# Earlier gate-1 modulation rows inside the second modulation sweep, and router matmuls moved one trip later

A Trainium2 kernel in raw Bass, reviewed for correctness before it was run.

## The reference

~~~python
import jax, jax.numpy as jnp
from jax import lax
import numpy as np
D_MODEL = 1024
BATCH = 1
SEQ = 128
DEPTH = 1
DEC_BATCH = 1
DEC_SEQ = 512
PAST_LEN = 256
GRID_W = 64
NA_HEADS = 8
HEAD_DIM = 64
NA_WIDTH = NA_HEADS * HEAD_DIM
WIN_ROWS = 8
WIN_COLS = 16
POOL_WINDOWS = (2, 4, 8, 16)
N_POOL_GROUPS = 4
POOL_GROUP_DIM = 128
POOL_WIDTH = N_POOL_GROUPS * POOL_GROUP_DIM
POOL_OUT_DIM = D_MODEL // N_POOL_GROUPS
N_EXPERTS = 16
CAPACITY_FACTOR = 2
D_EXPERT = 2752
N_MOD = 6
Q_BLOCK = 128
IN_WIDTH = 3 * NA_WIDTH + POOL_WIDTH + 2 * D_MODEL
EPS = 1e-6
NEG_INF = -1e30
kernel_name = "hybrid_na_pool_ecmoe_diffusion_step"
def rms_norm(x, g):
    x32 = x.astype(jnp.float32)
    y = x32 * lax.rsqrt(jnp.mean(x32 * x32, axis=-1, keepdims=True) + EPS)
    return (y * g.astype(jnp.float32)).astype(x.dtype)
def ada_mod(cond, w_ada, b_ada):
    m = jax.nn.silu(cond) @ w_ada + b_ada
    return jnp.split(m[:, None, :], N_MOD, axis=-1)
def mixer_projections(h, w_in, q_g, k_g):
    B, L, _ = h.shape
    p = h @ w_in
    cuts = [NA_WIDTH, 2 * NA_WIDTH, 3 * NA_WIDTH, 3 * NA_WIDTH + POOL_WIDTH,
            3 * NA_WIDTH + POOL_WIDTH + D_MODEL]
    q, k, v, u, ga, gb = jnp.split(p, cuts, axis=-1)
    q = rms_norm(q.reshape(B, L, NA_HEADS, HEAD_DIM), q_g)
    k = rms_norm(k.reshape(B, L, NA_HEADS, HEAD_DIM), k_g)
    v = v.reshape(B, L, NA_HEADS, HEAD_DIM)
    return q, k, v, u, ga, gb
def context_attention(q, k, v):
    B, L, H, dh = q.shape
    nblk = L // Q_BLOCK
    qb = q.reshape(B, nblk, Q_BLOCK, H, dh).transpose(1, 0, 2, 3, 4)
    def one_block(qblk):
        s = jnp.einsum('bqhd,bkhd->bhqk', qblk, k).astype(jnp.float32) * (HEAD_DIM ** -0.5)
        p = jax.nn.softmax(s, axis=-1)
        return jnp.einsum('bhqk,bkhd->bqhd', p.astype(v.dtype), v)
    o = lax.map(one_block, qb)
    return o.transpose(1, 0, 2, 3, 4).reshape(B, L, H * dh)
def latent_neighbourhood_attention(q, k, v, k_ctx, v_ctx, rpb):
    B, L, H, dh = q.shape
    rows = L // GRID_W
    kr = min(WIN_ROWS, rows)
    r = jnp.arange(rows)
    row_start = jnp.clip(r - kr // 2, 0, rows - kr)
    row_idx = row_start[:, None] + jnp.arange(kr)[None, :]
    qg = q.reshape(B, rows, GRID_W, H, dh)
    kg = k.reshape(B, rows, GRID_W, H, dh)[:, row_idx]
    vg = v.reshape(B, rows, GRID_W, H, dh)[:, row_idx]
    col = jnp.arange(GRID_W)
    col_start = jnp.clip(col - WIN_COLS // 2, 0, GRID_W - WIN_COLS)
    in_win = (col[None, :] >= col_start[:, None]) & (col[None, :] < col_start[:, None] + WIN_COLS)
    ro_idx = row_idx - r[:, None] + (WIN_ROWS - 1)
    co_idx = jnp.clip(col[None, :] - col[:, None], -(WIN_COLS - 1), WIN_COLS - 1) + (WIN_COLS - 1)
    bias = rpb[:, ro_idx[:, None, :, None], co_idx[None, :, None, :]].astype(jnp.float32)
    scale = HEAD_DIM ** -0.5
    s_loc = jnp.einsum('brqhd,brkwhd->bhrqkw', qg, kg).astype(jnp.float32) * scale + bias[None]
    s_loc = jnp.where(in_win[:, None, :], s_loc, NEG_INF)
    s_ctx = jnp.einsum('brqhd,bchd->bhrqc', qg, k_ctx).astype(jnp.float32) * scale
    n_loc = kr * GRID_W
    s = jnp.concatenate([s_loc.reshape(B, H, rows, GRID_W, n_loc), s_ctx], axis=-1)
    p = jax.nn.softmax(s, axis=-1)
    p_loc = p[..., :n_loc].reshape(B, H, rows, GRID_W, kr, GRID_W).astype(v.dtype)
    p_ctx = p[..., n_loc:].astype(v.dtype)
    o = (jnp.einsum('bhrqkw,brkwhd->brqhd', p_loc, vg)
         + jnp.einsum('bhrqc,bchd->brqhd', p_ctx, v_ctx))
    return o.reshape(B, L, H * dh)
def multiscale_pool(u, w_pool, pool_scale):
    B, L, _ = u.shape
    u32 = u.astype(jnp.float32).reshape(B, L, N_POOL_GROUPS, POOL_GROUP_DIM)
    cs = jnp.concatenate([jnp.zeros((B, 1, N_POOL_GROUPS, POOL_GROUP_DIM), jnp.float32),
                          jnp.cumsum(u32, axis=1)], axis=1)
    t = jnp.arange(L)[:, None]
    w = jnp.array(POOL_WINDOWS, jnp.int32)[None, :]
    lo = jnp.clip(t - w // 2, 0, L)
    hi = jnp.clip(t + w - w // 2, 0, L)
    gid = jnp.arange(N_POOL_GROUPS)[None, :]
    sums = cs[:, hi, gid] - cs[:, lo, gid]
    cnt = (hi - lo).astype(jnp.float32)[None, :, :, None]
    pooled = (sums / cnt - u32).astype(u.dtype)
    out = jnp.einsum('blgc,gcd->blgd', pooled, w_pool).reshape(B, L, D_MODEL)
    return out * pool_scale
def expert_choice_ffn(h, w_router, w_gate, w_up, w_down):
    B, L, D = h.shape
    n = B * L
    xt = h.reshape(n, D)
    aff = jax.nn.softmax((xt @ w_router).astype(jnp.float32), axis=-1)
    cap = max(1, (CAPACITY_FACTOR * n) // N_EXPERTS)
    g, idx = lax.top_k(aff.T, cap)
    xe = xt[idx]
    a = jnp.einsum('ecd,edf->ecf', xe, w_gate)
    b = jnp.einsum('ecd,edf->ecf', xe, w_up)
    ye = jnp.einsum('ecf,efd->ecd', jax.nn.silu(a) * b, w_down) * g[..., None].astype(h.dtype)
    out = jnp.zeros((n, D), h.dtype).at[idx.reshape(-1)].add(ye.reshape(-1, D))
    return out.reshape(B, L, D)
def trunk_layer(x, cond, p, k_ctx=None, v_ctx=None):
    sh1, sc1, g1, sh2, sc2, g2 = ada_mod(cond, p['w_ada'], p['b_ada'])
    h = rms_norm(x, p['norm1']) * (1 + sc1) + sh1
    q, k, v, u, ga, gb = mixer_projections(h, p['w_in'], p['q_g'], p['k_g'])
    if k_ctx is None:
        att = context_attention(q, k, v)
    else:
        att = latent_neighbourhood_attention(q, k, v, k_ctx, v_ctx, p['rpb'])
    o_a = att @ p['w_att_proj']
    o_b = multiscale_pool(u, p['w_pool'], p['pool_scale'])
    merged = jax.nn.sigmoid(ga) * o_a + jax.nn.sigmoid(gb) * o_b
    x = x + g1 * (merged @ p['w_out'])
    h = rms_norm(x, p['norm2']) * (1 + sc2) + sh2
    x = x + g2 * expert_choice_ffn(h, p['w_router'], p['w_gate_e'], p['w_up_e'], p['w_down_e'])
    return x, k, v
def setup_inputs(seed: int = 0) -> dict:
    key = jax.random.key(seed)
    ks = jax.random.split(key, 24)
    def nrm(k, shape, s):
        return jax.random.normal(k, shape, jnp.float32) * s
    return {
        'x_prompt': nrm(ks[0], (BATCH, SEQ, D_MODEL), 1.0),
        'x_sample': nrm(ks[1], (DEC_BATCH, DEC_SEQ, D_MODEL), 1.0),
        'cache_k': nrm(ks[2], (DEC_BATCH, DEPTH, PAST_LEN, NA_HEADS, HEAD_DIM), 1.0),
        'cache_v': nrm(ks[3], (DEC_BATCH, DEPTH, PAST_LEN, NA_HEADS, HEAD_DIM), 1.0),
        'c': nrm(ks[4], (DEC_BATCH, D_MODEL), 1.0),
        'c_ctx': nrm(ks[5], (D_MODEL,), 1.0),
        'norm1_g': 1.0 + nrm(ks[6], (DEPTH, D_MODEL), 0.02),
        'norm2_g': 1.0 + nrm(ks[7], (DEPTH, D_MODEL), 0.02),
        'w_ada': nrm(ks[8], (DEPTH, D_MODEL, N_MOD * D_MODEL), 0.5 * D_MODEL ** -0.5),
        'b_ada': nrm(ks[9], (DEPTH, N_MOD * D_MODEL), 0.02),
        'w_in': nrm(ks[10], (DEPTH, D_MODEL, IN_WIDTH), D_MODEL ** -0.5),
        'q_norm_g': 1.0 + nrm(ks[11], (DEPTH, HEAD_DIM), 0.02),
        'k_norm_g': 1.0 + nrm(ks[12], (DEPTH, HEAD_DIM), 0.02),
        'rpb': nrm(ks[13], (DEPTH, NA_HEADS, 2 * WIN_ROWS - 1, 2 * WIN_COLS - 1), 0.1),
        'w_att_proj': nrm(ks[14], (DEPTH, NA_WIDTH, D_MODEL), NA_WIDTH ** -0.5),
        'w_pool': nrm(ks[15], (DEPTH, N_POOL_GROUPS, POOL_GROUP_DIM, POOL_OUT_DIM), POOL_GROUP_DIM ** -0.5),
        'pool_scale': 1.0 + nrm(ks[16], (DEPTH, D_MODEL), 0.02),
        'w_out': nrm(ks[17], (DEPTH, D_MODEL, D_MODEL), D_MODEL ** -0.5),
        'w_router': nrm(ks[18], (DEPTH, D_MODEL, N_EXPERTS), D_MODEL ** -0.5),
        'w_gate_e': nrm(ks[19], (DEPTH, N_EXPERTS, D_MODEL, D_EXPERT), D_MODEL ** -0.5),
        'w_up_e': nrm(ks[20], (DEPTH, N_EXPERTS, D_MODEL, D_EXPERT), D_MODEL ** -0.5),
        'w_down_e': nrm(ks[21], (DEPTH, N_EXPERTS, D_EXPERT, D_MODEL), D_EXPERT ** -0.5),
    }
def reference(x_prompt, x_sample, cache_k, cache_v, c, c_ctx, norm1_g, norm2_g, w_ada, b_ada,
              w_in, q_norm_g, k_norm_g, rpb, w_att_proj, w_pool, pool_scale, w_out,
              w_router, w_gate_e, w_up_e, w_down_e):
    params = []
    for layer in range(DEPTH):
        params.append({
            'norm1': norm1_g[layer], 'norm2': norm2_g[layer],
            'w_ada': w_ada[layer], 'b_ada': b_ada[layer], 'w_in': w_in[layer],
            'q_g': q_norm_g[layer], 'k_g': k_norm_g[layer], 'rpb': rpb[layer],
            'w_att_proj': w_att_proj[layer], 'w_pool': w_pool[layer],
            'pool_scale': pool_scale[layer], 'w_out': w_out[layer],
            'w_router': w_router[layer], 'w_gate_e': w_gate_e[layer],
            'w_up_e': w_up_e[layer], 'w_down_e': w_down_e[layer],
        })
    y_prompt = x_prompt
    k_states, v_states = [], []
    for layer in range(DEPTH):
        y_prompt, k_l, v_l = trunk_layer(y_prompt, c_ctx[None, :], params[layer])
        k_states.append(k_l)
        v_states.append(v_l)
    state_k_ctx = jnp.stack(k_states, axis=1)
    state_v_ctx = jnp.stack(v_states, axis=1)
    y_sample = x_sample
    for layer in range(DEPTH):
        y_sample, _, _ = trunk_layer(y_sample, c, params[layer], cache_k[:, layer], cache_v[:, layer])
    return (y_prompt, y_sample, state_k_ctx, state_v_ctx)
_drawn_inputs = setup_inputs
def setup_inputs(seed=0):
    import zlib
    import numpy as np
    out = dict(_drawn_inputs(seed))
    spreads = {}
    factors = {'cache_k': 5.817,
     'cache_v': 4.794,
     'norm1_g': 2.865,
     'norm2_g': 8.0,
     'q_norm_g': 8.0,
     'k_norm_g': 3.116,
     'rpb': 200.0,
     'pool_scale': 8.0}
    for name, (base, spread) in spreads.items():
        noise = np.random.default_rng([zlib.crc32(name.encode()), seed]).standard_normal(out[name].shape)
        drawn = base * np.exp(spread * noise) if base else spread * noise
        out[name] = __import__('jax').numpy.asarray(drawn.astype(out[name].dtype))
    for name, factor in factors.items():
        out[name] = (out[name] * factor).astype(out[name].dtype)
    return out
~~~

## The kernel before

This version passed the check below.

Parts that the change does not touch are left out, as marked.

~~~python
from contextlib import ExitStack
import numpy as np
import concourse.bass as bass
from concourse import mybir
D = 1024
KD = D // 128
LAT, CTX = 512, 128
TOK = LAT + CTX
NT = TOK // 128
GRID_W, GRID_R = 64, 8
H, DH = 8, 64
PAST = 256
NE = 16
F = 2752
CAP_L, CAP_C = 2 * LAT // NE, 2 * CTX // NE
SLOTS = CAP_L + CAP_C
FC = 512
NCH = -(-F // FC)
NFB = -(-F // 128)
RING = 6
SLOT = KD * 512
PIECE = SLOT // 2
WBUF = 3
STREAM = 3
EPS = 1e-6
UNITS = 4 * H
WINDOW_BASE = (0, 8, 24, 32)
BIAS_VARIANT = (0, 1, 1, 2)
POOL_HALO = 8
ADA1 = [("ada", n) for n in range(4)]
QKV = [("in", 1), ("in", 0), ("in", 2)]
GATES = [("in", n) for n in range(3, 8)]
ADA2 = [("ada", n) for n in range(4, 12)]
TAIL = [("att", 0), ("out", 0), ("out", 1)]
CHUNKS = ADA1 + QKV + GATES + ADA2 + TAIL
C_QKV, C_GATES, C_ADA2, C_TAIL = 4, 7, 12, 20
USES = [len([i for i in range(len(CHUNKS)) if i % STREAM == s]) if s < STREAM else 0 for s in range(RING)]
def start(c):
    return 0 if c == 0 else F - (NCH - c) * FC
def width(c):
    return start(c + 1) - start(c) if c + 1 < NCH else FC
def fblocks(c):
    w = width(c)
    n = 128 if w % 128 == 0 else w // 2
    return [(f, n) for f in range(0, w, n)]
ORDER = [("gate", 0), ("up", 0)]
for _c in range(1, NCH):
    ORDER += [("gate", _c), ("up", _c), ("down", _c - 1)]
ORDER += [("down", NCH - 1)]
PIECES = []
for _j, (_kind, _c) in enumerate(ORDER):
    if _kind == "down":
        _n = len(fblocks(_c))
        PIECES += [(_j, _kind, _c, b, 2) for b in range(0, _n, 2)]
    elif width(_c) * KD <= PIECE:
        PIECES += [(_j, _kind, _c, 0, KD)]
    else:
        PIECES += [(_j, _kind, _c, b, KD // 2) for b in (0, KD // 2)]
NP = len(PIECES)
assert NP % WBUF == 0 and len(ORDER) % RING == 0
FIRST = {p[1:3]: min(i for i, q in enumerate(PIECES) if q[1:3] == p[1:3]) for p in PIECES}
LAST = {p[1:3]: max(i for i, q in enumerate(PIECES) if q[1:3] == p[1:3]) for p in PIECES}
SCALE_AT = 1
SCATTER_AT = 4
def step_kernel(nc, a, out):
    f32, f32r, u32 = mybir.dt.float32, mybir.dt.float32r, mybir.dt.uint32
    ALU = mybir.AluOpType
    ACT = mybir.ActivationFunctionType
    AX = mybir.AxisListType.X
# ... lines 70 to 80 left out
    NR = H * 15 * 31
    with ExitStack() as ctx:
# ... lines 83 to 89 left out
        def sem(name):
            return ctx.enter_context(nc.semaphore(name))
        rpb_pad = nc.dram_tensor("rpb_pad", [1, NR + 32], f32, kind="Internal").ap()
        xn_rows = nc.dram_tensor("xn_rows", [TOK, D], f32, kind="Internal").ap()
# ... lines 94 to 131 left out
        def at(buf, start, *shape):
# ... lines 133 to 135 left out
            v = buf[:, start:start + n]
            if len(shape) == 2:
                return v.rearrange("p (a b) -> p a b", b=shape[1])
            if len(shape) == 3:
                return v.rearrange("p (a b c) -> p a b c", b=shape[1], c=shape[2])
            return v
# ... lines 142 to 149 left out
        att = [at(mixer, 26624, 512), at(mixer, 35840, 512)]
        k_state = at(mixer, 26624, H, DH)
        attT = at(mixer, 27136, 4, TOK)
        k_past = at(mixer, 27136, 2, 512)
        bias = at(mixer, 29696, 3 * H, 32, GRID_R)
        gbT = at(mixer, 12288, KD, TOK)
        pooledT = at(mixer, 17408, 4, TOK)
        u_lat = at(mixer, 19968, 4, LAT + 2 * POOL_HALO)
        u_ctx = at(mixer, 22080, 4, CTX + 2 * POOL_HALO)
        win = [at(mixer, 22656, LAT + 2 * POOL_HALO), at(mixer, 23184, LAT + 2 * POOL_HALO)]
        w_pool = at(mixer, 24576, 4, 256)
        gate1_row = at(mixer, 29696, 2, D)
        gaT = at(mixer, 31744, KD, TOK)
        rows = misc[0:90, 3072:3200]
        xn = [at(misc, 0, D), at(misc, 1024, D)]
        squares = [at(misc, 2048, 512), at(misc, 2560, 512)]
        normed = [at(misc, 3072, 512), at(misc, 3584, 512)]
        probs = [at(misc, 0, 512), at(misc, 512, 512)]
        mod_row = at(misc, 2048, 2, 512)
        q_apart = misc[:, 2048:4096].rearrange("p (b o h n) -> p b o h n", b=2, o=2, h=4)
        probsT = [at(misc, 1024, 512), at(misc, 1536, 512)]
        diag = at(misc, 2048, 4, 128)
        diag2 = [at(misc, 2048, 4, 128), at(misc, 2560, 4, 128)]
        gated = at(misc, 0, D)
        h2T = at(misc, 1024, KD, 128)
        square_junk = at(misc, 2048, D)
        mask = at(misc, 4096, 3, 32)
        pool_fix = at(misc, 4192, 4, 2, 8)
        ones = at(misc, 4256, 128)
        slot_sets = at(misc, 4384, 2, SLOTS)
        condT = at(misc, 4544, 2, KD)
        sigT = at(misc, 4560, 2 * KD)
        gT = at(misc, 4576, 1, 2)
        kg_row = at(mixer, 36352, DH)
        w_router = at(hT_all.rearrange("p k t -> p (k t)"), 0, KD, NE)
        xn2 = [at(hT_all.rearrange("p k t -> p (k t)"), 1024 * (1 + i), D) for i in range(2)]
        aff = at(hT_all.rearrange("p k t -> p (k t)"), 3072, NT, NE)
        affN = misc[0:NE, 0:TOK]
        left = misc[0:NE, 640:640 + TOK]
        best = misc[0:NE, 1280:1280 + SLOTS]
        best_place = misc[0:NE, 1360:1360 + SLOTS]
        found = misc[0:NE, 1440:1440 + SLOTS].bitcast(u32)
        found_col = misc[0:NE, 1520:1520 + SLOTS].bitcast(u32)
        ss1, rs1 = small[:, 0:5], small[:, 5:10]
        ss_qk = [small[:, 16:24], small[:, 24:32]]
# ... lines 195 to 201 left out
        ps = ctx.enter_context(nc.psum_tensor("ps", [128, 8, 512], f32))
# ... lines 203 to 289 left out
        def _(sp):
# ... lines 291 to 320 left out
            sp.wait_ge(gate_done, 20)
            sp.dma_start(w_router, a["w_router"][0].rearrange("(k p) n -> p k n", p=128)).then_inc(router_loaded, 16)
            sp.wait_ge(merged, KD)
            for j in (2, 3, 4, 5):
# ... lines 325 to 332 left out
            J = len(ORDER)
# ... lines 334 to 346 left out
        def _(pe):
# ... lines 348 to 350 left out
            def product(m, bank):
# ... lines 352 to 356 left out
                last.then_inc(mod_done, 1)
            def turn_modulation(m, bank, o):
                pe.wait_ge(mod_copied, m + 1)
                for b in range(4):
                    last = tr(ps[:, bank, o + 2 * b:o + 2 * b + 2], mod_row[0:2, m % 2, b * 128:(b + 1) * 128],
                              ident[0:2, 0:2])
                last.then_inc(mod_turned, 1)
            def turn_x(t):
                pe.wait_ge(x_normed, t + 1)
# ... lines 366 to 424 left out
            NU = UNITS + 2
            for u in range(NU + 3):
# ... lines 427 to 452 left out
                if 2 <= u <= NU + 1:
# ... lines 454 to 460 left out
                    if m < UNITS:
# ... lines 462 to 464 left out
                        for i in range(4):
                            last = mm(ps[:, 5 + j % 2, h * DH:(h + 1) * DH], probsT[m % 2][:, i * 128:(i + 1) * 128],
                                      vk[i][:, h * DH:(h + 1) * DH], start=(i == 0), stop=(i == 3))
                    else:
                        for i in range(4):
                            h = 2 * i + m - UNITS
                            last = mm(ps[:, 5, h * DH:(h + 1) * DH], probsT[m % 2][:, i * 128:(i + 1) * 128],
                                      v_tok[:, 4, h * DH:(h + 1) * DH], start=True, stop=True)
                    last.then_inc(pv_done, 1)
                if u >= 3 and (u - 3) % H == H - 1 or u == NU + 2:
                    j = min((u - 3) // H, 4)
                    pe.wait_ge(att_scaled, j + 1)
                    if j:
                        pe.wait_ge(attT_ready, j)
                    for i in range(4):
                        last = tr(ps[:, 7, i * 128:(i + 1) * 128], att[j % 2][:, i * 128:(i + 1) * 128], ident)
                    last.then_inc(att_turned, 1)
            pe.wait_ge(probs_ready, NU)
            pe.wait_ge(probsT_ready, NU)
            pe.wait_ge(att_scaled, 5)
            for i in range(20):
                c = C_GATES + i // 4
                if i % 4 == 0:
                    chunk_arrived(c)
                if i >= 3:
                    pe.wait_ge(gate_copied, 2 * (i - 2))
                w = chunk_slot(c)
                for k in range(KD):
                    lhsT = w[:, k, i % 4 * 128:(i % 4 + 1) * 128]
                    mm(ps[:, i % 3, :], lhsT, hT[:, k, 0:LAT], start=(k == 0), stop=(k == KD - 1))
                    last = mm(ps[:, 3 + i % 3, 0:CTX], lhsT, hT[:, k, LAT:TOK], start=(k == 0), stop=(k == KD - 1))
                last.then_inc(gate_done, 1)
            pe.wait_ge(gate_copied, 36)
            for m in range(C_QKV, C_QKV + len(ADA2)):
                product(m, (2, 5)[m % 2])
                if m > C_QKV:
                    turn_modulation(m - 1, 6, 8 * (m - 1))
            turn_modulation(m, 6, 8 * m)
            pe.wait_ge(attT_ready, 5)
            for i in range(4):
                pe.wait_ge(diag_ready, i + 1)
                if i:
                    pe.wait_ge(row_copied, i)
                mm(ps[:, 7, :], ones, diag, start=True, stop=True).then_inc(row_done, 1)
            chunk_arrived(C_TAIL)
            pe.wait_ge(pool_loaded, 16)
            pe.wait_ge(pooled_ready, 2 * 4)
            pe.wait_ge(gate_copied, 40)
            wa = stream[C_TAIL % STREAM].rearrange("p (k n) -> p k n", n=D)
            for n in range(KD):
                if n == 1:
                    pe.wait_ge(mod_ready, 1)
                    pe.wait_ge(row_copied, 4)
                if n >= 2:
                    pe.wait_ge(merged, n - 1)
                b = n % 2 * 4
                for k in range(4):
                    lhsT = wa[:, k, n * 128:(n + 1) * 128]
                    mm(ps[:, b, :], lhsT, attT[:, k, 0:LAT], start=(k == 0), stop=(k == 3))
                    last = mm(ps[:, b + 1, 0:CTX], lhsT, attT[:, k, LAT:TOK], start=(k == 0), stop=(k == 3))
                lhsT = w_pool[:, n // 2, n % 2 * 128:(n % 2 + 1) * 128]
                mm(ps[:, b + 2, :], lhsT, pooledT[:, n // 2, 0:LAT], start=True, stop=True)
                last2 = mm(ps[:, b + 3, 0:CTX], lhsT, pooledT[:, n // 2, LAT:TOK], start=True, stop=True)
                last2.then_inc(branches_done, 1)
            for i in range(2):
                chunk_arrived(C_TAIL + 1 + i)
            pe.wait_ge(merged, KD)
            pe.wait_ge(router_loaded, 16)
            for t in range(NT + 2):
                if t < NT:
                    if t >= 2:
                        pe.wait_ge(x2_ready, t - 1)
                    for half in range(2):
                        w = chunk_slot(C_TAIL + 1 + half)
                        for k in range(KD):
                            last = mm(ps[:, t % 2 * 2 + half, :], gaT[:, k, t * 128:(t + 1) * 128], w[:, k, :],
                                      start=(k == 0), stop=(k == KD - 1))
                    last.then_inc(out_done, 1)
                if 1 <= t <= NT:
                    m = t - 1
                    pe.wait_ge(xn2_ready, m + 1)
                    if m:
                        pe.wait_ge(h2_ready, m)
                    for k in range(KD):
                        last = tr(ps[:, 4 + k // 4, k % 4 * 128:(k % 4 + 1) * 128],
                                  xn2[m % 2][:, k * 128:(k + 1) * 128], ident)
                    last.then_inc(xn2_turned, 1)
                    pe.wait_ge(h2_ready, m + 1)
                    for k in range(KD):
                        last = mm(ps[:, 6, m * NE:(m + 1) * NE], h2T[:, k, :], w_router[:, k, :],
                                  start=(k == 0), stop=(k == KD - 1))
                    last.then_inc(logits_done, 1)
            pe.wait_ge(aff_ready, 1)
            for t in range(NT):
                last = tr(ps[0:NE, 7 if t < 4 else 4, t % 4 * 128:(t % 4 + 1) * 128], aff[:, t, :], ident)
            last.then_inc(aff_turned, 1)
            pe.wait_ge(x2_ready, NT)
            for i in range(4):
                pe.wait_ge(diag2_ready, i + 1)
                mm(ps[0:SLOTS, i // 2, :], slot_sets[:, i % 2, :], diag2[i % 2], start=(i % 2 == 0), stop=(i % 2 == 1)
                   ).then_inc(row2_done, 1)
            pe.wait_ge(best_ready, 1)
            tr(ps[0:SLOTS, 5, 0:NE], best, ident[0:NE, 0:NE])
            tr(ps[0:SLOTS, 5, NE:2 * NE], best_place, ident[0:NE, 0:NE]).then_inc(best_turned, 1)
            def turn_gathered(e):
                pe.wait_ge(gathered, 16 * (e + 1))
                for d in range(KD):
                    last = tr(ps[:, d // 4 * 2, d % 4 * SLOTS:(d % 4 + 1) * SLOTS], x_rows[:, d * 128:(d + 1) * 128],
                              ident[0:SLOTS, 0:SLOTS])
                last.then_inc(xe_turned, 1)
            def turn_hidden(e, c):
                pe.wait_ge(h_done, e * NCH + c + 1)
                for b, (f, n) in enumerate(fblocks(c)):
                    last = tr(ps[0:n, 6, b * SLOTS:(b + 1) * SLOTS], hid[:, c % 2, f:f + n], ident[0:SLOTS, 0:SLOTS])
                last.then_inc(h_turned, 1)
            def scatter(e, i):
                pe.wait_ge(added, e * 2 * NT + i + 1)
                t, half = divmod(i, 2)
                for n, y in enumerate((y_hi, y_lo)):
                    last = mm(ps[:, 7, :], back[:, t * 128:(t + 1) * 128], y[:, half * 512:(half + 1) * 512],
                              start=(n == 0), stop=(n == 1))
                last.then_inc(scattered, 1)
# ... lines 587 to 641 left out
        def _(act):
            A = nc.scalar.activation
# ... lines 644 to 652 left out
            for i, name in enumerate(("q_norm_g", "k_norm_g")):
                for half in range(2):
                    act.dma_start(rows[88 + i:89 + i, half * DH:(half + 1) * DH], a[name]).then_inc(rows_loaded, 16)
            act.dma_start(misc[:, 4096:4544], a["const_mixer"]).then_inc(consts_loaded, 16)
            act.dma_start(kg_row, a["k_norm_g"].broadcast_to([128, DH])).then_inc(consts_loaded, 16)
            act.dma_start(rpb_pad[:, 16:16 + NR], rpb_flat).then_inc(pad_written, 16)
            act.dma_start(rpb_pad[:, 0:16], rpb_flat[:, 0:16]).then_inc(pad_written, 16)
            act.dma_start(rpb_pad[:, 16 + NR:32 + NR], rpb_flat[:, NR - 16:NR]).then_inc(pad_written, 16)
            def copy_modulation(m, bank):
                act.wait_ge(mod_done, m + 1)
                A(mod_row[0:2, m % 2, :], ps[0:2, bank, :], ACT.Copy).then_inc(mod_copied, 1)
            def copy_h(t):
                act.wait_ge(x_turned, t + 1)
                b = 2 * (t % 3)
                A(hT[:, :, t * 128:(t + 1) * 128].rearrange("p (a k) n -> p a k n", a=2),
                  ps[:, b:b + 2, :].rearrange("p a (k n) -> p a k n", n=128), ACT.Copy).then_inc(h_copied, 1)
            act.wait_ge(cond_turned, 1)
            A(sigT, ps[:, 7, 0:2 * KD], ACT.Sigmoid).then_inc(cond_sig, 1)
# ... lines 671 to 685 left out
            for t in range(2):
                act.wait_ge(past_turned, t + 1)
                A(kT[:, :, TOK + t * 128:TOK + (t + 1) * 128],
                  ps[:, 6 * t, :].rearrange("p (k n) -> p k n", n=128), ACT.Copy).then_inc(past_ready, 1)
            def turned_out(m):
                act.wait_ge(qk_turned, m + 1)
# ... lines 692 to 694 left out
            for i in range(3 * NT):
# ... lines 696 to 702 left out
                else:
                    A(v_tok[:, i - 2 * NT, :], ps[:, i % 4, :], ACT.Copy).then_inc(v_copied, 1)
                if 1 <= i <= 2 * NT:
                    turned_out(i - 1)
# ... lines 707 to 712 left out
            NU = UNITS + 2
            for u in range(NU + 1):
                if u < NU:
# ... lines 716 to 718 left out
                    if u < UNITS:
                        A(probs[u % 2], ps[:, u % 3, :], ACT.Exp, bias=negmax[:, u:u + 1],
                          accum_out=expsum[:, u:u + 1]).then_inc(probs_ready, 1)
                    else:
                        for i in range(4):
                            h = 2 * i + u - UNITS
# ... lines 725 to 727 left out
                if u >= 1:
                    m = u - 1
                    act.wait_ge(probs_turned, m + 1)
                    if m >= 2:
                        act.wait_ge(pv_done, m - 1)
                    A(probsT[m % 2], ps[:, 3 + m % 2, :], ACT.Copy).then_inc(probsT_ready, 1)
            act.wait_ge(halo_ready, 2)
            act.wait_ge(attT_ready, 5)
            for i in range(20):
                act.wait_ge(gate_done, i + 1)
                lat, con = ps[:, i % 3, :], ps[:, 3 + i % 3, 0:CTX]
                if i < 4:
                    A(u_lat[:, i, POOL_HALO:POOL_HALO + LAT].rearrange("p (r c) -> p r c", c=GRID_W),
                      lat.rearrange("p (c r) -> p r c", r=GRID_R), ACT.Copy).then_inc(gate_copied, 1)
                    A(u_ctx[:, i, POOL_HALO:POOL_HALO + CTX], con, ACT.Copy).then_inc(gate_copied, 1)
                else:
                    g = (gaT if i < 12 else gbT)[:, (i - 4) % KD, :]
                    A(g[:, 0:LAT], lat, ACT.Sigmoid).then_inc(gate_copied, 1)
                    A(g[:, LAT:TOK], con, ACT.Sigmoid).then_inc(gate_copied, 1)
            for m in range(C_QKV, C_QKV + len(ADA2)):
                copy_modulation(m, (2, 5)[m % 2])
            for i in range(4):
                act.wait_ge(row_done, i + 1)
                A(gate1_row[:, i // 2, i % 2 * 512:(i % 2 + 1) * 512], ps[:, 7, :], ACT.Copy).then_inc(row_copied, 1)
            for t in range(NT + 1):
                if t >= 1:
                    m = t - 1
                    act.wait_ge(xn2_turned, m + 1)
                    if m:
                        act.wait_ge(logits_done, m)
                    for k in range(KD):
                        last = A(h2T[:, k, :], ps[:, 4 + k // 4, k % 4 * 128:(k % 4 + 1) * 128], ACT.Identity,
                                 scale=scale2[:, k, m // 4:m // 4 + 1], bias=modT[:, 24 + k, m // 4:m // 4 + 1])
                    last.then_inc(h2_ready, 1)
                if t < NT:
                    act.wait_ge(x2_ready, t + 1)
                    A(square_junk, x[:, t, :], ACT.Square, accum_out=ss2[:, t:t + 1]).then_inc(squared2, 1)
                    act.wait_ge(ms2_ready, t + 1)
                    A(rs2[:, t:t + 1], ss2[:, t:t + 1], ACT.Sqrt).then_inc(root2, 1)
                    act.wait_ge(xn2_ready, t + 1)
                    act.dma_start(xn_rows[t * 128:(t + 1) * 128, :], xn2[t % 2]
                                  ).then_inc(rows_saved[t % 2], 16)
            act.wait_ge(max2_ready, 1)
            A(aff, aff, ACT.Exp).then_inc(exp2_ready, 1)
            for half in range(2):
                act.wait_ge(row2_done, 2 * half + 2)
                A(gate2_row[:, half * 512:(half + 1) * 512], ps[0:SLOTS, half, :], ACT.Copy).then_inc(gate2_ready, 1)
            def high_columns(e):
                act.wait_ge(xe_mod, e + 1)
                A(xe_hi[:, :, :], xe_f, ACT.Copy).then_inc(xe_high, 1)
            def silu(e, c):
                act.wait_ge(pieces_used, WBUF + e * NP + LAST["gate", c] + 1)
                if c < 2:
                    act.wait_ge(h_turned, e * NCH + NCH)
                else:
                    act.wait_ge(h_turned, e * NCH + NCH + c - 1)
                A(hid[:, c % 2, 0:width(c)], ps[0:SLOTS, c % 2, 0:width(c)], ACT.Silu).then_inc(silu_ready, 1)
            def high_hidden(e, c):
                act.wait_ge(h_turned, e * NCH + NCH + c + 1)
                kb, nb = fblocks(c)[0][1], len(fblocks(c))
                A(hT_hi[0:kb, c % 2, 0:nb, :], ps[0:kb, 6, 0:nb * SLOTS].rearrange("p (b s) -> p b s", s=SLOTS),
                  ACT.Copy).then_inc(h_high, 1)
            def high_rows(e):
                act.wait_ge(y_scaled, e + 1)
                act.wait_ge(scattered, 2 * NT * (e + 1))
                A(y_hi[:, :], y_f[0:SLOTS, :], ACT.Copy).then_inc(y_high, 1)
            high_columns(0)
            with act.Fori(0, NE) as e:
                for p, (j, kind, c, b0, nb) in enumerate(PIECES):
# ... lines 797 to 799 left out
                    rows_, n = piece_shape(p)
                    A(w_hi[0:rows_, p % WBUF, 0:n], piece(p), ACT.Copy).then_inc(hi_ready, 1)
                    for cc in range(NCH):
                        if cc < NCH - 1 and p == LAST["up", cc + 1]:
# ... lines 804 to 814 left out
        def _(dve):
            V = nc.vector
            steps = [0]
            def then(ins):
                steps[0] += 1
                ins.then_inc(dve_step, 1)
# ... lines 821 to 824 left out
            dve.wait_ge(vec_done, 1)
            V.tensor_copy(vecT[:, :], ps[:, 7, 128:218]).then_inc(vec_ready, 1)
            dve.wait_ge(vec_ready, 1)
            V.tensor_scalar(gT[:, 0, 0:1], vecT[:, 88:89], DH ** -0.5, None, ALU.mult)
            V.tensor_copy(gT[:, 0, 1:2], vecT[:, 89:90])
            dve.wait_ge(squared1, NT)
            V.tensor_scalar(ss1, ss1, 1.0 / D, EPS, ALU.mult, ALU.add).then_inc(ms1_ready, 1)
            dve.wait_ge(root1, 1)
            then(V.reciprocal(rs1, rs1))
            for t in range(NT):
                if t >= 2:
                    dve.wait_ge(x_turned, t - 1)
                V.tensor_scalar(xn[t % 2], x[:, t, :], rs1[:, t:t + 1], None, ALU.mult).then_inc(x_normed, 1)
            b_ada = vecT[:, 40:88]
            dve.wait_ge(mod_turned, C_QKV)
            then(V.tensor_tensor(modT[:, 0:16, :], ps[:, 7, 32:64].rearrange("p (n c) -> p n c", c=2),
                                 b_ada[:, 0:16].unsqueeze(2).broadcast_to([128, 16, 2]), ALU.add))
# ... lines 842 to 844 left out
            for k in range(KD):
                V.tensor_scalar(hT[:, k, 0:LAT], hT[:, k, 0:LAT], scale1[:, k, 0:1], modT[:, k, 0:1], ALU.mult, ALU.add)
                V.tensor_scalar(hT[:, k, LAT:TOK], hT[:, k, LAT:TOK], scale1[:, k, 1:2], modT[:, k, 1:2],
                                ALU.mult, ALU.add).then_inc(h_ready, 1)
            for i in range(2 * NT):
                dve.wait_ge(qk_squared, i + 1)
                then(V.tensor_reduce(ss_qk[i % 2], squares[i % 2].rearrange("p (h d) -> p h d", d=DH), AX, ALU.add))
                V.tensor_scalar(ss_qk[i % 2], ss_qk[i % 2], 1.0 / DH, EPS, ALU.mult, ALU.add).then_inc(qk_ms, 1)
                dve.wait_ge(qk_root, i + 1)
                then(V.reciprocal(rs_qk[i % 2], rs_qk[i % 2]))
                if i >= 2:
                    dve.wait_ge(qk_turned, i - 1)
                V.tensor_tensor(normed[i % 2].rearrange("p (h d) -> p h d", d=DH),
                                ps[:, i % 4, :].rearrange("p (h d) -> p h d", d=DH),
                                rs_qk[i % 2].unsqueeze(2).broadcast_to([128, H, DH]), ALU.mult).then_inc(qk_normed, 1)
                if i == NT - 1:
                    dve.wait_ge(qk_normed, NT)
                    dve.wait_ge(consts_loaded, 32)
                    V.tensor_tensor(k_state, normed[i % 2].rearrange("p (h d) -> p h d", d=DH),
                                    kg_row.unsqueeze(1).broadcast_to([128, H, DH]), ALU.mult).then_inc(kstate_ready, 1)
            NU = UNITS + 2
            dve.wait_ge(bias_ready, 3)
            def finish_tile(j):
# ... lines 868 to 874 left out
                V.tensor_tensor(att[j % 2].rearrange("p (h d) -> p h d", d=DH),
                                ps[:, 5 + j % 2, :].rearrange("p (h d) -> p h d", d=DH),
                                inv_sum.unsqueeze(2).broadcast_to([128, H, DH]), ALU.mult).then_inc(att_scaled, 1)
            def copy_turned(j):
                dve.wait_ge(att_turned, j + 1)
                V.tensor_copy(attT[:, :, j * 128:(j + 1) * 128],
                              ps[:, 7, :].rearrange("p (k n) -> p k n", n=128)).then_inc(attT_ready, 1)
            for u in range(NU):
                dve.wait_ge(scores_done, u + 1)
                s = ps[:, u % 3, :]
                if u < UNITS:
                    j, h = divmod(u, H)
                    then(V.tensor_tensor(s[:, 0:256], s[:, 0:256],
                                         bias[:, BIAS_VARIANT[j] * H + h].rearrange("p c r -> p (c r)"), ALU.add))
                    V.tensor_reduce(negmax[:, u:u + 1], s, AX, ALU.max, negate=True).then_inc(max_ready, 1)
                else:
                    V.tensor_reduce(negmax_c[:, u - UNITS:H:2], s.rearrange("p (h n) -> p h n", n=128), AX, ALU.max,
                                    negate=True).then_inc(max_ready, 1)
                if u >= 10 and u % H == 2 and u < NU - 1:
                    finish_tile(u // H - 1)
# ... lines 895 to 902 left out
            for g in range(4):
                dve.wait_ge(gate_copied, 2 * (g + 1))
                for u_set, L, order in ((u_lat, LAT, True), (u_ctx, CTX, False)):
                    u, c = u_set[:, g, :], POOL_HALO
                    w, reach = 1, POOL_HALO - 1
                    then(V.tensor_tensor(win[0][:, 1:L + 2 * c], u[:, 0:L + 2 * c - 1], u[:, 1:L + 2 * c], ALU.add))
                    lo, hi, cur = 1, L + 2 * c, 0
                    for n in range(g):
                        sh = 1 << n
                        then(V.tensor_tensor(win[1 - cur][:, lo + sh:hi - sh], win[cur][:, lo:hi - 2 * sh],
                                             win[cur][:, lo + 2 * sh:hi], ALU.add))
                        lo, hi, cur = lo + sh, hi - sh, 1 - cur
                    f = win[cur]
                    then(V.tensor_tensor(f[:, c:c + 8], f[:, c:c + 8], pool_fix[:, g, 0, :], ALU.mult))
                    then(V.tensor_tensor(f[:, c + L - 8:c + L], f[:, c + L - 8:c + L], pool_fix[:, g, 1, :], ALU.mult))
                    if order:
                        dst = pooledT[:, g, 0:LAT].rearrange("p (c r) -> p r c", r=GRID_R)
                        fi = f[:, c:c + L].rearrange("p (r c) -> p r c", c=GRID_W)
                        ui = u[:, c:c + L].rearrange("p (r c) -> p r c", c=GRID_W)
                    else:
                        dst, fi, ui = pooledT[:, g, LAT:TOK], f[:, c:c + L], u[:, c:c + L]
                    V.scalar_tensor_tensor(dst, fi, 1.0 / (2 << g), ui, ALU.mult, ALU.subtract).then_inc(pooled_ready, 1)
                    dve.wait_ge(pooled_ready, 2 * g + (1 if order else 2))
            dve.wait_ge(mod_turned, C_QKV + len(ADA2))
            then(V.tensor_tensor(modT[:, 16:48, :], ps[:, 6, 32:96].rearrange("p (n c) -> p n c", c=2),
                                 b_ada[:, 16:48].unsqueeze(2).broadcast_to([128, 32, 2]), ALU.add))
            V.scalar_tensor_tensor(scale2[:, :, :], modT[:, 32:40, :], 1.0,
                                   vecT[:, 24:32].unsqueeze(2).broadcast_to([128, 8, 2]), ALU.add, ALU.mult
                                   ).then_inc(mod_ready, 1)
            for i in range(4):
                if i:
                    dve.wait_ge(row_done, i)
                cols = modT[:, 16 + i % 2 * 4:20 + i % 2 * 4, i // 2:i // 2 + 1]
                V.tensor_tensor(diag, ident.unsqueeze(1).broadcast_to([128, 4, 128]),
                                cols.broadcast_to([128, 4, 128]), ALU.mult).then_inc(diag_ready, 1)
            for n in range(KD):
                dve.wait_ge(branches_done, n + 1)
                b = n % 2 * 4
                for o, m, w in ((0, LAT, 0), (LAT, CTX, 1)):
                    V.tensor_tensor(gaT[:, n, o:o + m], gaT[:, n, o:o + m], ps[:, b + w, 0:m], ALU.mult)
                    then(V.scalar_tensor_tensor(gbT[:, n, o:o + m], ps[:, b + 2 + w, 0:m], vecT[:, 32 + n:33 + n],
                                                gbT[:, n, o:o + m], ALU.mult, ALU.mult))
                V.tensor_tensor(gaT[:, n, :], gaT[:, n, :], gbT[:, n, :], ALU.add).then_inc(merged, 1)
            dve.wait_ge(row_copied, 4)
            for t in range(NT):
                dve.wait_ge(out_done, t + 1)
                b, s = t % 2 * 2, int(t == 4)
                then(V.tensor_tensor(gated.rearrange("p (a n) -> p a n", a=2), ps[:, b:b + 2, :],
                                     gate1_row[:, s, :].rearrange("p (a n) -> p a n", a=2), ALU.mult))
                V.tensor_tensor(x[:, t, :], x[:, t, :], gated, ALU.add).then_inc(x2_ready, 1)
                dve.wait_ge(squared2, t + 1)
                V.tensor_scalar(ss2[:, t:t + 1], ss2[:, t:t + 1], 1.0 / D, EPS, ALU.mult, ALU.add
                                ).then_inc(ms2_ready, 1)
                dve.wait_ge(root2, t + 1)
                then(V.reciprocal(rs2[:, t:t + 1], rs2[:, t:t + 1]))
                if t >= 2:
                    dve.wait_ge(rows_saved[t % 2], 16 * (t // 2))
                    dve.wait_ge(xn2_turned, t - 1)
                V.tensor_scalar(xn2[t % 2], x[:, t, :], rs2[:, t:t + 1], None, ALU.mult).then_inc(xn2_ready, 1)
            dve.wait_ge(logits_done, NT)
            logits = ps[:, 6, 0:NT * NE].rearrange("p (t n) -> p t n", n=NE)
            then(V.tensor_reduce(rmax, logits, AX, ALU.max))
            V.tensor_tensor(aff, logits, rmax.unsqueeze(2).broadcast_to([128, NT, NE]), ALU.subtract
                            ).then_inc(max2_ready, 1)
            dve.wait_ge(exp2_ready, 1)
            then(V.tensor_reduce(rsum, aff, AX, ALU.add))
            then(V.reciprocal(rsum, rsum))
            V.tensor_tensor(aff, aff, rsum.unsqueeze(2).broadcast_to([128, NT, NE]), ALU.mult
                            ).then_inc(aff_ready, 1)
            dve.wait_ge(aff_turned, 1)
            V.tensor_copy(affN[:, 0:LAT].rearrange("p (r c) -> p r c", c=GRID_W),
                          ps[0:NE, 7, :].rearrange("p (c r) -> p r c", r=GRID_R))
            then(V.tensor_copy(affN[:, LAT:TOK], ps[0:NE, 4, 0:CTX]))
            for o, m, s0, cap in ((0, LAT, 0, CAP_L), (LAT, CTX, CAP_L, CAP_C)):
                src, dst = affN[:, o:o + m], left[:, o:o + m]
# ... lines 978 to 1005 left out
            def fit_columns(e):
                dve.wait_ge(xe_turned, e + 1)
                X = ps[:, 0:3:2, 0:4 * SLOTS].rearrange("p a (k s) -> p a k s", s=SLOTS)
# ... lines 1009 to 1019 left out
            def hidden(e, c):
                dve.wait_ge(pieces_used, WBUF + e * NP + LAST["up", c] + 1)
                dve.wait_ge(silu_ready, e * NCH + c + 1)
                h = hid[:, c % 2, 0:width(c)]
                V.tensor_tensor(h, h, ps[0:SLOTS, 2 + c % 2, 0:width(c)], ALU.mult).then_inc(h_done, 1)
            def low_hidden(e, c):
                dve.wait_ge(h_high, e * NCH + c + 1)
# ... lines 1027 to 1030 left out
            def scale_rows(e):
                dve.wait_ge(pieces_used, WBUF + e * NP)
                dve.wait_ge(xe_ready, e + 1)
                V.scalar_tensor_tensor(y_f[0:SLOTS, :].rearrange("p (a n) -> p a n", a=2), ps[0:SLOTS, 4:6, :],
                                       gates[:, ds(e, 1)], gate2_row[:, :].rearrange("p (a n) -> p a n", a=2),
                                       ALU.mult, ALU.mult).then_inc(y_scaled, 1)
            def add_back(e, i):
                dve.wait_ge(scattered, 2 * NT + e * 2 * NT + i + 1)
                t, half = divmod(i, 2)
                xt = x[:, t, half * 512:(half + 1) * 512]
                V.tensor_tensor(xt, xt, ps[:, 7, :], ALU.add).then_inc(added, 1)
            fit_columns(0)
            dve.wait_ge(iota_loaded, 16)
# ... lines 1044 to 1073 left out
        def _(pool):
# ... lines 1075 to 1082 left out
            G = nc.gpsimd
# ... lines 1084 to 1088 left out
            for j in range(NT):
# ... lines 1090 to 1096 left out
                pool.wait_ge(q_spread, j + 1)
            pool.wait_ge(mod_ready, 1)
            pool.wait_ge(squared2, NT)
            for i in range(4):
# ... lines 1101 to 1103 left out
                G.tensor_tensor(diag2[i % 2], ident.unsqueeze(1).broadcast_to([128, 4, 128]),
                                cols.broadcast_to([128, 4, 128]), ALU.mult).then_inc(diag2_ready, 1)
            pool.wait_ge(rows_saved[0], 16 * 3)
            pool.wait_ge(rows_saved[1], 16 * 2)
# ... lines 1108 to 1128 left out
def _constants():
# ... lines 1130 to 1146 left out
    iota = np.tile(np.arange(TOK, dtype=np.float32), (SLOTS, 1))
    return {"const_keep": keep, "const_mixer": mixer, "const_iota": iota}
_OUTS = {"y_prompt": (1, CTX, D), "y_sample": (1, LAT, D), "state_k": (CTX, H * DH), "state_v": (CTX, H * DH)}
def kernel(**inputs):
# ... lines 1151 to 1155 left out
    for name, v in {**inputs, **_constants()}.items():
        v = np.ascontiguousarray(v)
        arrays[f"in_{name}"] = v
        a[name] = nc.dram_tensor(f"in_{name}", v.shape, mybir.dt.from_np(v.dtype), kind="ExternalInput").ap()
    for name, shape in _OUTS.items():
        out[name] = nc.dram_tensor(f"out_{name}", shape, mybir.dt.float32, kind="ExternalOutput").ap()
# ... lines 1162 to 1166 left out
~~~

## The change

The first residual gate needs only modulation chunks 4 and 5, so its four broadcast rows are now built while chunks 7 to 10 are still being multiplied, instead of after all twelve chunks. Chunks 4 and 5 are transposed into PSUM bank 0 so the vector engine can read them while later chunks go to bank 6, and `diag` moves away from `mod_row`, which is still live. In the output phase, each token tile's router matmuls are issued one trip later, after that trip's output matmuls where it has any, so TensorE has work while ScalarE builds `h2T`.

~~~diff
--- before.py
+++ after.py
@@ -33,8 +33,9 @@
 ADA2 = [("ada", n) for n in range(4, 12)]
 TAIL = [("att", 0), ("out", 0), ("out", 1)]
 CHUNKS = ADA1 + QKV + GATES + ADA2 + TAIL
 C_QKV, C_GATES, C_ADA2, C_TAIL = 4, 7, 12, 20
+GATE1_END = C_QKV + 2
 USES = [len([i for i in range(len(CHUNKS)) if i % STREAM == s]) if s < STREAM else 0 for s in range(RING)]
 def start(c):
     return 0 if c == 0 else F - (NCH - c) * FC
 def width(c):
@@ -167,9 +168,9 @@
         probs = [at(misc, 0, 512), at(misc, 512, 512)]
         mod_row = at(misc, 2048, 2, 512)
         q_apart = misc[:, 2048:4096].rearrange("p (b o h n) -> p b o h n", b=2, o=2, h=4)
         probsT = [at(misc, 1024, 512), at(misc, 1536, 512)]
-        diag = at(misc, 2048, 4, 128)
+        diag = at(misc, 3072, 4, 128)
         diag2 = [at(misc, 2048, 4, 128), at(misc, 2560, 4, 128)]
         gated = at(misc, 0, D)
         h2T = at(misc, 1024, KD, 128)
         square_junk = at(misc, 2048, D)
@@ -493,20 +494,21 @@
                     lhsT = w[:, k, i % 4 * 128:(i % 4 + 1) * 128]
                     mm(ps[:, i % 3, :], lhsT, hT[:, k, 0:LAT], start=(k == 0), stop=(k == KD - 1))
                     last = mm(ps[:, 3 + i % 3, 0:CTX], lhsT, hT[:, k, LAT:TOK], start=(k == 0), stop=(k == KD - 1))
                 last.then_inc(gate_done, 1)
-            pe.wait_ge(gate_copied, 36)
+            pe.wait_ge(gate_copied, 38)
+            pe.wait_ge(attT_ready, 5)
             for m in range(C_QKV, C_QKV + len(ADA2)):
                 product(m, (2, 5)[m % 2])
                 if m > C_QKV:
-                    turn_modulation(m - 1, 6, 8 * (m - 1))
+                    turn_modulation(m - 1, 6 if m - 1 >= GATE1_END else 0, 8 * (m - 1))
+                i = m - GATE1_END - 1
+                if 0 <= i < 4:
+                    pe.wait_ge(diag_ready, i + 1)
+                    if i:
+                        pe.wait_ge(row_copied, i)
+                    mm(ps[:, 7, :], ones, diag, start=True, stop=True).then_inc(row_done, 1)
             turn_modulation(m, 6, 8 * m)
-            pe.wait_ge(attT_ready, 5)
-            for i in range(4):
-                pe.wait_ge(diag_ready, i + 1)
-                if i:
-                    pe.wait_ge(row_copied, i)
-                mm(ps[:, 7, :], ones, diag, start=True, stop=True).then_inc(row_done, 1)
             chunk_arrived(C_TAIL)
             pe.wait_ge(pool_loaded, 16)
             pe.wait_ge(pooled_ready, 2 * 4)
             pe.wait_ge(gate_copied, 40)
@@ -529,8 +531,14 @@
             for i in range(2):
                 chunk_arrived(C_TAIL + 1 + i)
             pe.wait_ge(merged, KD)
             pe.wait_ge(router_loaded, 16)
+            def router(m):
+                pe.wait_ge(h2_ready, m + 1)
+                for k in range(KD):
+                    last = mm(ps[:, 6, m * NE:(m + 1) * NE], h2T[:, k, :], w_router[:, k, :],
+                              start=(k == 0), stop=(k == KD - 1))
+                last.then_inc(logits_done, 1)
             for t in range(NT + 2):
                 if t < NT:
                     if t >= 2:
                         pe.wait_ge(x2_ready, t - 1)
@@ -539,22 +547,17 @@
                         for k in range(KD):
                             last = mm(ps[:, t % 2 * 2 + half, :], gaT[:, k, t * 128:(t + 1) * 128], w[:, k, :],
                                       start=(k == 0), stop=(k == KD - 1))
                     last.then_inc(out_done, 1)
+                if t >= 2:
+                    router(t - 2)
                 if 1 <= t <= NT:
                     m = t - 1
                     pe.wait_ge(xn2_ready, m + 1)
-                    if m:
-                        pe.wait_ge(h2_ready, m)
                     for k in range(KD):
                         last = tr(ps[:, 4 + k // 4, k % 4 * 128:(k % 4 + 1) * 128],
                                   xn2[m % 2][:, k * 128:(k + 1) * 128], ident)
                     last.then_inc(xn2_turned, 1)
-                    pe.wait_ge(h2_ready, m + 1)
-                    for k in range(KD):
-                        last = mm(ps[:, 6, m * NE:(m + 1) * NE], h2T[:, k, :], w_router[:, k, :],
-                                  start=(k == 0), stop=(k == KD - 1))
-                    last.then_inc(logits_done, 1)
             pe.wait_ge(aff_ready, 1)
             for t in range(NT):
                 last = tr(ps[0:NE, 7 if t < 4 else 4, t % 4 * 128:(t % 4 + 1) * 128], aff[:, t, :], ident)
             last.then_inc(aff_turned, 1)
@@ -745,11 +748,12 @@
                     A(g[:, 0:LAT], lat, ACT.Sigmoid).then_inc(gate_copied, 1)
                     A(g[:, LAT:TOK], con, ACT.Sigmoid).then_inc(gate_copied, 1)
             for m in range(C_QKV, C_QKV + len(ADA2)):
                 copy_modulation(m, (2, 5)[m % 2])
-            for i in range(4):
-                act.wait_ge(row_done, i + 1)
-                A(gate1_row[:, i // 2, i % 2 * 512:(i % 2 + 1) * 512], ps[:, 7, :], ACT.Copy).then_inc(row_copied, 1)
+                i = m - GATE1_END - 1
+                if 0 <= i < 4:
+                    act.wait_ge(row_done, i + 1)
+                    A(gate1_row[:, i // 2, i % 2 * 512:(i % 2 + 1) * 512], ps[:, 7, :], ACT.Copy).then_inc(row_copied, 1)
             for t in range(NT + 1):
                 if t >= 1:
                     m = t - 1
                     act.wait_ge(xn2_turned, m + 1)
@@ -922,20 +926,23 @@
                     else:
                         dst, fi, ui = pooledT[:, g, LAT:TOK], f[:, c:c + L], u[:, c:c + L]
                     V.scalar_tensor_tensor(dst, fi, 1.0 / (2 << g), ui, ALU.mult, ALU.subtract).then_inc(pooled_ready, 1)
                     dve.wait_ge(pooled_ready, 2 * g + (1 if order else 2))
-            dve.wait_ge(mod_turned, C_QKV + len(ADA2))
-            then(V.tensor_tensor(modT[:, 16:48, :], ps[:, 6, 32:96].rearrange("p (n c) -> p n c", c=2),
-                                 b_ada[:, 16:48].unsqueeze(2).broadcast_to([128, 32, 2]), ALU.add))
-            V.scalar_tensor_tensor(scale2[:, :, :], modT[:, 32:40, :], 1.0,
-                                   vecT[:, 24:32].unsqueeze(2).broadcast_to([128, 8, 2]), ALU.add, ALU.mult
-                                   ).then_inc(mod_ready, 1)
+            dve.wait_ge(mod_turned, GATE1_END)
+            then(V.tensor_tensor(modT[:, 16:24, :], ps[:, 0, 32:48].rearrange("p (n c) -> p n c", c=2),
+                                 b_ada[:, 16:24].unsqueeze(2).broadcast_to([128, 8, 2]), ALU.add))
             for i in range(4):
                 if i:
                     dve.wait_ge(row_done, i)
                 cols = modT[:, 16 + i % 2 * 4:20 + i % 2 * 4, i // 2:i // 2 + 1]
                 V.tensor_tensor(diag, ident.unsqueeze(1).broadcast_to([128, 4, 128]),
                                 cols.broadcast_to([128, 4, 128]), ALU.mult).then_inc(diag_ready, 1)
+            dve.wait_ge(mod_turned, C_QKV + len(ADA2))
+            then(V.tensor_tensor(modT[:, 24:48, :], ps[:, 6, 48:96].rearrange("p (n c) -> p n c", c=2),
+                                 b_ada[:, 24:48].unsqueeze(2).broadcast_to([128, 24, 2]), ALU.add))
+            V.scalar_tensor_tensor(scale2[:, :, :], modT[:, 32:40, :], 1.0,
+                                   vecT[:, 24:32].unsqueeze(2).broadcast_to([128, 8, 2]), ALU.add, ALU.mult
+                                   ).then_inc(mod_ready, 1)
             for n in range(KD):
                 dve.wait_ge(branches_done, n + 1)
                 b = n % 2 * 4
                 for o, m, w in ((0, LAT, 0), (LAT, CTX, 1)):
~~~

## The check

The check is the build for the chip, then a run in the instruction-level simulator with its race detector on. The run must end, and the outputs must be finite and agree with the reference within bounds. The ways it can end:

A. it passes
B. a data race: two accesses to the same memory (SBUF, PSUM or DRAM) that nothing orders, a PSUM bank conflict among them
C. a semaphore race: a wait that different increments can meet, or an increment or clear that is not ordered with a wait and can change what the wait sees
D. deadlock or hang: instructions wait on each other for ever, whether the build finds the cycle, the simulator stops, or the run times out
E. NaN or inf turns up in an output or on the way
F. wrong values: finite, but they differ from the reference by more than the check allows
G. a read of memory that was never written or still holds another tile's data, or an access out of bounds
H. the build refuses the kernel: no space, an operand or instruction that the hardware rules do not allow, or a check of the builder such as low-precision accumulation
I. the chip stops the program with an error

## The review, before the run

**PSUM bank 0 (new use).**
- The last gate user is `i = 18`. Its two copies bring `gate_copied` to 38, and PE now waits for exactly `pe.wait_ge(gate_copied, 38)`.
- `turn_modulation` for m = 4 and 5 writes columns 32:40 and 40:48. DVE reads `ps[:, 0, 32:48]` after `mod_turned` reaches `GATE1_END` = 6, which is the turn of m = 5.
- The next writer of bank 0 is branch trip n = 0. PE has passed `diag_ready` by then. DVE increments that only after the `modT` add, which goes through `then`. Safe.

**Bank 6.**
- Turns m = 6..11 fill columns 48:96, and DVE reads exactly `48:96` after `mod_turned` 12.
- The next PE write is n = 1 (b + 2 = 6), behind `mod_ready`. That semaphore is still incremented after this read.

**Bank 7.**
- The rows overwrite the attention transposes. `pe.wait_ge(attT_ready, 5)` now precedes the loop.
- Between rows PE waits `row_copied` i. Branch n = 1 waits `row_copied` 4.

**Banks 2 and 5.** They alternate as before. `turn_modulation(m-2)` has waited for the copy out of the bank before `product(m)` writes it. The last gate users (i = 17) are covered by 38.

**`diag` at misc 3072:3584.**
- `mod_row` occupies 2048:3072, so ScalarE's copies for m = 6..11 no longer meet DVE's writes.
- Earlier owners of the new range are `rows`, `normed` and `q_apart`. The last PE reads of these precede the transposes that raise `mod_turned`. Pool's writes of `q_apart` were waited on by PE.
- Later, `square_junk` and `diag2` end at 3072.
- DVE rewrites `diag` only after `row_done` i.

**`gate1_row`** (mixer 29696:31744) overlaps the dead `bias`. ScalarE passed `attT_ready` 5 before the gates, so DVE has finished its bias adds. `attT` ends at 29696 and `gaT` starts at 31744.

**Deadlock in the interleaved loop.**
- Row i sits at m = 7 + i on both PE and ScalarE: 7, 8, 9, 10. All four rows run.
- At m = 7 PE does `product(7)`, then `turn(6)`, then waits `diag_ready` 1. DVE needs only `mod_turned` 6, already given at m = 6, and pooling that depends on earlier gate copies.
- ScalarE copies chunk 7 before it waits `row_done` 1, so `turn(7)` at m = 8 is supplied. Row 1 then needs `row_copied` 1, which follows row 0.
- DVE waits `mod_turned` 12 only after its fourth `diag`, which needs `row_done` 3 only. No cycle.

**Router pipeline (NT = 5, trips t = 0..6).**
- `router(t-2)` runs at t = 2..6, giving five `logits_done`. The loop already ran to NT + 2.
- The removed `h2_ready` wait guarded banks 4 and 5. For t ≥ 2, `router(t-2)` waits `h2_ready` t−1 = m just before the transposes for m = t−1, so the guard remains. At t = 1, `merged` KD covers those banks.
- `h2T` is single. ScalarE waits `logits_done` m before writing tile m. PE issues `router(m-1)` before the transposes of m, so that wait is met.
- `xn2` reuse still waits `xn2_turned` t−1 and the row save.
- Output banks 0–3 still wait `x2_ready`. The later `aff` transposes into bank 4 follow `router(4)`, which waited `h2_ready` 5.

**Shapes and numerics.**
- `modT[:, 16:24]` is 8 × 2 from 16 columns, and `24:48` is 24 × 2 from 48.
- Chunks 4 and 5 are columns 2048:3072 of the modulation, which is g1. The arithmetic is unchanged.
- Router groups in bank 6 still run one at a time, each with its own `start`. The Trainium skill's PSUM page says that flag clears written bits, not data, so earlier logits survive.

**Least trusted place.** Early reuse of misc 3072 and bank 0, because some code around it is not shown. Every visible owner is ordered.

A 93%, B 3%, C 0.5%, D 1.5%, E 0.3%, F 0.8%, G 0.5%, H 0.3%, I 0.1%

Forecast: A.

## The result

The version passed the check.

## Which parts matter

Each of these was run through the same check:

- the change without its part at lines 552 to 751 (from `pe.wait_ge(h2_ready, m + 1)`) of the kernel before: deadlocked ("DeadlockException: Deadlock detected! / simulate(): machine quiescent with 63 timeline(s) still parked — deadlock: /   core 0 I-1672: parked on DeviceAcquire { device: Engine { engine: PE, component: WAIT_STAGE }, role: OTHER, parts: DeviceParts { mask: 65535, mode: 0 } }")
- the change without its part at lines 926 to 938 (from `dve.wait_ge(mod_turned, C_QKV + len(ADA2))`) of the kernel before: deadlocked ("DeadlockException: Deadlock detected! / simulate(): machine quiescent with 64 timeline(s) still parked — deadlock: /   core 0 I-1655: parked on DeviceAcquire { device: Engine { engine: PE, component: WAIT_STAGE }, role: OTHER, parts: DeviceParts { mask: 65535, mode: 0 } }")

## Why

The version passed, and the deciding places are the waits between TensorE, ScalarE and VectorE in the modulation sweep. Two runs with a part left out bear on them.

**Rows on TensorE and ScalarE.** Both engines handle row i at trip m = 7 + i, from the same `i = m - GATE1_END - 1`. TensorE runs `product(7)`, `turn_modulation(6, ...)` and row 0. ScalarE copies chunk 7 and then row 0, so `row_copied` 1 needs nothing that TensorE issues after asking for it at m = 8.

The run without the part at lines 552 to 751 deadlocked. That part includes ScalarE's move of the row copies. Without it, TensorE at m = 8 has issued `product(8)` and stops at `pe.wait_ge(row_copied, i)` with i = 1. ScalarE has copied chunk 8 and stops in `copy_modulation(9)`, which needs `mod_done` 10. `product(9)` lies after TensorE's stop, and the first row copy lies after ScalarE's copy of chunk 11.

The same part removes the old router matmuls. The run does not separate the two pieces, but the row wait comes first in TensorE's order.

**Rows on VectorE.** VectorE now waits `dve.wait_ge(mod_turned, GATE1_END)`, that is 6. Four turns come from the first sweep, and the turns of chunks 4 and 5 are issued at m = 5 and 6.

The run without lines 926 to 938 deadlocked. There VectorE waits for 12 turns before its first `diag`. TensorE at m = 7 has issued seven turns and waits `diag_ready` 1, and the remaining five lie after that wait. In the passing version the wait for 12 follows the fourth `diag`, which needs only `row_done` 3.

**PSUM bank 0.** VectorE reads chunks 4 and 5 while TensorE goes on to `turn_modulation(6, ...)`, and nothing orders those two. Bank 0 keeps them apart. Had all turns stayed in bank 6, the read and the turn would share a bank, which the Trainium skill's PSUM page forbids even at different columns (not run). TensorE next writes bank 0 at branch n = 0, after it has seen `diag_ready`.

**`diag`.** At misc 3072 it clears `mod_row`, which occupies 2048 to 3072 and stays in use through chunk 11. At its old place, VectorE's writes would fall on rows that ScalarE and TensorE still use (not run).

**Waits that may be redundant.** `pe.wait_ge(gate_copied, 38)` covers i = 18, the last gate user of bank 0. But `turn_modulation(4, ...)` also waits `mod_copied` 5, and ScalarE reaches that copy only after all forty gate copies. ScalarE likewise passes `attT_ready` 5 before its first gate copy, so TensorE's own wait for it follows from `gate_copied`. So the step from 36 to 38 and the moved `attT_ready` wait may be more than the check needs (not run). On the lines shown, the `gate_copied` wait itself is still needed at 36: `product(4)` writes bank 2 before any turn, and the gate loop's own last wait is for 34, short of the two copies of i = 17 out of banks 2 and 5.

**Router.** `router(t - 2)` waits `h2_ready` t − 1, exactly the value the deleted guard asked for before the transposes into banks 4 and 5. It also supplies `logits_done` m before the transposes of tile m, so ScalarE may refill the single `h2T`. Trips 2 to 6 give five increments. The wait on `xn2_ready` m + 1 points the same way: it needs `root2` m + 1, which ScalarE raises after the `h2T` build of tile m − 1 in its own order. Whether banks 4 and 5 need the `h2_ready` wait as well is not settled (not run).

The bodies of `then` and `product` are only partly shown, so the order inside them rests on the pass.

## On a chip

The check does not measure whether the interleaving saves time: the aim is a busier TensorE, and the skill page on TensorE says its clock depends on recent activity, so only a profile on a chip would tell. Nothing shown covers a chip run of this kernel.

## The review in hindsight

The review was right, and its deadlock paragraph decided it. It placed row i at m = 7 + i on both engines, noted that "ScalarE copies chunk 7 before it waits `row_done` 1", and that "DVE waits `mod_turned` 12 only after its fourth `diag`, which needs `row_done` 3 only". The two runs with a part left out undo the ScalarE placement and the VectorE placement respectively, and both deadlock, so these were the load-bearing steps.

Its router step, that `router(t-2)` "waits `h2_ready` t−1 = m", correctly found the replacement for the deleted guard. It gave the 38 as what protects bank 0; the later `mod_copied` wait already implies it through ScalarE's order. The step is right as written, and the review also used the 38 for banks 2 and 5, which `product` writes before that later wait.

## What to carry to other kernels

When work is moved into the middle of a loop on one engine, move its partners on every other engine to the matching trip, and write out each wait with its count at that trip: both runs with one engine left at the old place deadlocked. Check also that no producer of a waited count sits after the new wait in the same engine's order. When a partial result is read early, give it a PSUM bank that the continuing writer does not touch, or order the two with a semaphore; collisions go by bank and quadrant, not by column.
